# A change to a kernel

A Trainium2 kernel in raw Bass. Each change is traced through the code before it is run; then its result is given, and at the end why.

## The inputs

From the reference program:

~~~python
D_MODEL = 1024
BATCH = 1
SEQ = 512
DEPTH = 1
HEAD_DIM = 64
N_HEADS_A = 8
N_KV_A = 2
N_HEADS_B = 8
N_KV_B = 2
WIDTH_A = N_HEADS_A * HEAD_DIM
WIDTH_B = N_HEADS_B * HEAD_DIM
MIX_WIDTH = WIDTH_A + WIDTH_B
Q_BLOCK = 128
WINDOW = 128
GRID_W = 64
ROPE_THETA = 10000.0
EPS = 1e-6
D_FF = ((8 * D_MODEL + 3 * 256 - 1) // (3 * 256)) * 256
IN_COLS = (N_HEADS_A + 2 * N_KV_A + N_HEADS_B + 2 * N_KV_B) * HEAD_DIM
SPLITS = tuple(int(s) for s in np.cumsum([WIDTH_A, N_KV_A * HEAD_DIM, N_KV_A * HEAD_DIM,
                                           WIDTH_B, N_KV_B * HEAD_DIM])[:])
PLE_DIM = 256
D_POOL = D_MODEL // 2
POOL_WINDOWS = (2, 4, 8, 16)
N_POOL_GROUPS = len(POOL_WINDOWS)
POOL_GROUP_DIM = D_POOL // N_POOL_GROUPS
SB_HEADS = 8
SB_HEAD_DIM = 64
D_SB = SB_HEADS * SB_HEAD_DIM
D_FF_2 = ((8 * D_MODEL // 3 + 255) // 256) * 256
D_IN = D_POOL + 3 * D_SB + 2 * D_MODEL
RMS_EPS = 1e-6
_drawn_inputs = setup_inputs
def setup_inputs(seed=0):
    out = dict(first_inputs(seed))
    for name, value in second_inputs(seed + 1).items():
        if name != "x":
            out[name + "_2"] = value
    return out
def setup_inputs(seed=0):
    import zlib
    import numpy as np
    out = dict(_drawn_inputs(seed))
    spreads = {}
    factors = {'sink_b': 8.0,
     'norm_mix_2': 7.882,
     'pool_scale_2': 8.0,
     'norm_ffn_2': 19.236,
     'norm_ple_2': 64.0,
     'norm_final_2': 7.431,
     'p_2': 3.765,
     'w_ple_gate_2': 5.641,
     'w_ple_proj_2': 3.772}
    for name, (base, spread) in spreads.items():
        noise = np.random.default_rng([zlib.crc32(name.encode()), seed]).standard_normal(out[name].shape)
        drawn = base * np.exp(spread * noise) if base else spread * noise
        out[name] = __import__('jax').numpy.asarray(drawn.astype(out[name].dtype))
    for name, factor in factors.items():
        out[name] = (out[name] * factor).astype(out[name].dtype)
    return out
~~~

## The kernel

This version passes the check below. Parts that the changes do not touch are left out, as marked.

~~~python
D = 1024
S = 512
P = 128
KD = D // P
FF = 2816
KF = FF // P
HD = 64
NH = 8
NB = S // P
EPS = 1e-6
SCALE = HD ** -0.5
POOL_WINDOWS = (2, 4, 8, 16)
PADW = 16
# ... lines 14 to 41 left out
G_SINK = G_QN + 4
G_COLS = G_SINK + NH
C_ID, C_ONE, C_TRI, C_NEG1, C_SMASK = (P * i for i in range(5))
C_INVC = 5 * P
C1_AT = C_INVC + 4 * PADW
C_HONE, C_MASK = C1_AT, C1_AT + 2 * P
C_COSA, C_SINA, C_COSB, C_SINB = (C1_AT + 4 * P + S * i for i in range(4))
C_COLS = C_SINB + S
SINK_AT = 3 * P
ORDER1 = [5, 4, 0, 10, 1, 2, 6, 3, 7, 8, 9, 11]
LATE1 = 9
LATE_ROPE, LATE_TR, LATE_V = {9: 4, 10: 13}, 23, 25
V1 = [5, 11]
NORMED = [4, 0, 1, 2, 3]
ROPED = [c for c in ORDER1 if c not in V1]
# ... lines 57 to 59 left out
STEPS = [(0, 2 * c + n, b, 0, NB) for c in range(NH // 2) for b in range(NB) for n in range(2)] + [
    (1, 2 * c + n, b, max(b - 1, 0), min(b + 2, NB)) for c in range(NH // 2) for b in range(NB) for n in range(2)]
def build(nc, xT, pT, weights, gains, consts, outT):
# ... lines 63 to 70 left out
    with ctx:
        def sb(name, shape, dt=f32, stack=ctx):
            return stack.enter_context(nc.sbuf_tensor(name, shape, dt))
# ... lines 74 to 80 left out
        with ExitStack() as attention:
            sb("w_hi_first", [P, 2, RAW], stack=attention)
            PT3 = sb("PT3", [P, NB, S], stack=attention)
# ... lines 84 to 92 left out
        ident = sb("ident", [P, P])
        ones = sb("ones", [P, P])
        gain = sb("gain", [P, G_COLS])
        stat = sb("stat", [P, 5, NB])
# ... lines 97 to 104 left out
        sqsum = sb("sqsum", [P, S])
        with ExitStack() as shared:
            diag = sb("diag", [P, NB, P], stack=shared)
        factors_sb = sb("factors_sb", [P, S])
        with ExitStack() as lowpart:
            h_lo = sb("h_lo", [P, KD, S], f32r, lowpart)
# ... lines 111 to 113 left out
        h_hi = sb("h_hi", [P, KD, S], f32r)
        with ExitStack() as st:
# ... lines 116 to 120 left out
            QA = sb("QA", [P, NH // 2, S], stack=st)
            QB = sb("QB", [P, NH // 2, S], stack=st)
            KA = sb("KA", [P, 2, S], stack=st)
            KB = sb("KB", [P, 2, S], stack=st)
            prob = sb("prob", [P, 3, S], stack=st)
            VA = sb("VA", [P, NB, P], stack=st)
            VB = sb("VB", [P, NB, P], stack=st)
            with ExitStack() as st2:
                c1 = sb("c1", [P, C_COLS - C1_AT], stack=st2)
            sb("c1_head", [P, C_COSA - C1_AT], stack=st)
            sb("c1_tables", [P, 4 * S], stack=st)
            PT = sb("PT", [P, 2, NB, S], stack=st)
            ysq = sb("ysq", [P, 2, S], stack=st)
            rt = sb("rt", [P, 5, S], stack=st)
# ... lines 135 to 142 left out
        with ExitStack() as st:
            with ExitStack() as st2:
                Q2 = sb("Q2", [P, 4, S], stack=st2)
                K2 = sb("K2", [P, 4, S], stack=st2)
                V2 = sb("V2", [P, NB, S], stack=st2)
# ... lines 148 to 161 left out
            GB = sb("GB", [P, KD, S], stack=st)
            UP = sb("UP", [P, 4, S], stack=st)
            inv_count = sb("inv_count", [P, 4 * PADW], stack=st)
            c2 = sb("c2", [P, 4 * P], f32r, st)
        with ExitStack() as st:
# ... lines 167 to 173 stand in the diff
        gate_ready = sem("gate_ready")
        hi_ready, lo_ready = sem("hi_ready"), sem("lo_ready")
        first_landed = [sem(f"first_landed{q}") for q in range(4)]
        first_hi, first_lo = sem("first_hi"), sem("first_lo")
        wq_landed, wq_hi_ready, wq_lo_ready = (sem(n) for n in ("wq_landed", "wq_hi_ready", "wq_lo_ready"))
        pool_done, pool_out = sem("pool_done"), sem("pool_out")
        group_done = sem("group_done")
        evac_act, evac_dve = sem("evac_act"), sem("evac_dve")
        x_landed = [sem(f"x_landed{i}") for i in range(5)]
        gain_landed, c0_landed, c1_landed, c2_landed, p_landed = (
# ... lines 184 to 192 stand in the diff
                             "pt_ready", "av_done", "ot_ready"))
        z_done, ln_done, sp_ready, sp_masked, cum_done, a_done, av2_done, ob_ready = (
            sem(n) for n in ("z_done", "ln_done", "sp_ready", "sp_masked", "cum_done", "a_done", "av2_done", "ob_ready"))
        c2_ready, sp_hi, sp_lo = sem("c2_ready"), sem("sp_hi"), sem("sp_lo")
        v2tr_done, v2_ready = sem("v2tr_done"), sem("v2_ready")
# ... lines 198 to 223 left out
        class Norm:
            def __init__(self, n, kind, before):
                self.n, self.before = n, before
# ... lines 227 to 243 left out
        n_group_a.r_bank = n_group_a.ss_bank = n_mix_pre.r_bank = n_mix_pre.ss_bank = SIDE_BANK
# ... lines 245 to 275 left out
                USED += [GROUP[phase, j + per - 1] for j in range(0, n, per)]
        assert len(USED) == N_UNITS
        block = ctx.enter_context(nc.Block())
        PT_slots = [PT[:, 0, :, :], PT[:, 1, :, :], w_raw[2][:, :].rearrange("p (k s) -> p k s", k=NB), PT3[:, :, :]]
# ... lines 280 to 285 stand in the diff
            return 4 + (s + 1) % 2
        def out_bank(c):
            return 6 if c < 7 else 5
        def roped_upto(j):
            return sum(c not in V1 for c in ORDER1[:j + 1])
# ... lines 291 to 342 left out
        def _(pool):
            def sum_squares(nm):
                if nm.before is not None:
                    pool.wait_ge(*nm.before.total(1))
                nc.gpsimd.memset(sqsum[:, :], 0.0).then_inc(nm.summed.sem, 1)
                for j in range(nm.sums - 1):
                    pool.wait_ge(*nm.squares(j + 1))
                    pool.wait_ge(*nm.summed(j + 1))
                    nc.gpsimd.tensor_tensor(sqsum[:, :], sqsum[:, :], sq[:, j % 2, :], ALU.add
                                            ).then_inc(nm.summed.sem, 1)
            def zero_masked(t):
                for at in (0, 512, 896, 1024):
                    v = t[:, at:at + P]
                    last = nc.gpsimd.affine_select(out=v, in_=v, compare_op=ALU.is_gt, fill=0.0, base=0,
# ... lines 357 to 363 stand in the diff
                pool.wait_ge(sp_ready, h + 1)
                zero_masked(E2[:, h % 2, :]).then_inc(sp_masked, 1)
            for nm in norms[7:]:
                sum_squares(nm)
        @block.tensor
        def _(pe):
            def mm(out, lhsT, rhs, start=True, stop=True, loose=False):
                return nc.tensor.matmul(out, lhsT, rhs, start=start, stop=stop, skip_group_check=loose)
            def three(bank, slot, t, hi, lo, start, stop):
                whi = (wp_hi if slot is None else w_hi[slot])[:, t * P:(t + 1) * P]
                wlo = (wp_lo if slot is None else w_lo[slot])[:, t * P:(t + 1) * P]
                mm(ps[:, bank, :], whi, hi, start, False)
                mm(ps[:, bank, :], whi, lo, False, False)
                return mm(ps[:, bank, :], wlo, hi, False, stop)
# ... lines 378 to 381 left out
            def group(slot, t0, ks, bank, hi, lo, start=True, stop=True, ready=None, hooks={}):
                for n, k in enumerate(ks):
                    if n in hooks:
                        hooks[n]()
                    if ready is not None:
# ... lines 387 to 390 left out
            def first_units(phase, u, units, ks, hi, lo, readies, before={}, per=2):
                for n, (k, ready) in enumerate(zip(ks, readies)):
                    if n in before:
                        before[n]()
# ... lines 395 to 407 left out
            def parts_of(count):
                return [count(k + 1) for k in KS]
            def unit(phase, u, j0, nchunks, ks, hi, lo, after=None, hooks={}):
                pe.wait_ge(lo_ready, u)
                for c in range(nchunks):
                    wait_bank(phase, j0 + c)
                    group(u % SLOTS, c * len(ks), ks, BANK[phase, j0 + c], hi, lo, hooks=hooks.get(j0 + c, {}))
                    if after:
                        after(j0 + c)
            def total(nm):
                if nm.before is None:
                    pe.wait_ge(c0_landed, 32)
                for src, ready, n in ((sqsum[:, :], nm.summed, nm.n), (sq[:, (nm.n - 1) % 2, :], nm.squares, nm.n)):
                    pe.wait_ge(*ready(n))
                    for b in range(NB):
                        last = mm(ps[:, nm.ss_bank, b:b + 1], src[:, b * P:(b + 1) * P], ones[:, 0:1],
                                  ready is nm.summed and b == 0, True, loose=True)
                last.then_inc(nm.total.sem, 1)
            def wide_total(nm):
                pe.wait_ge(*nm.summed(nm.sums))
# ... lines 428 to 433 stand in the diff
                    pe.wait_ge(*nm.before.factor_used)
                for b in range(NB):
                    last = spread(ps[:, nm.r_bank, b * P:(b + 1) * P], b)
                last.then_inc(nm.factor.sem, 1)
            KS = range(KD)
            def item(j):
                c = ORDER1[j]
                if c in V1:
                    pe.wait_ge(evac_act, EVAC["in1", j][1])
                    for b in range(NB):
                        last = nc.tensor.transpose(ps[:, vee_bank(j), b * P:(b + 1) * P],
                                                   y_of(j)[:, b * P:(b + 1) * P], ident[:, :])
                    last.then_inc(vtr_done, 1)
# ... lines 447 to 462 stand in the diff
                kind, h, b, k0, k1 = STEPS[2 * t]
                c = h // 2
                if t >= 2:
                    pe.wait_ge(exp_done, 2 * t - 2)
                else:
                    pe.wait_ge(evac_act, EVAC["in1", 10 + t][1])
# ... lines 469 to 474 stand in the diff
                    pe.wait_ge(v_ready, 2)
                q, k = (QA, KA) if kind == 0 else (QB, KB)
                w = (k1 - k0) * P
                at = SINK_AT - w if kind else 0
                if kind:
                    pe.wait_ge(sink_ready, 2 * (t - 16) + 2)
                for n in range(2):
                    r = slice(HD * n, HD * n + HD)
                    last = mm(ps[:, (2 * t + n) % 4, at:at + w], q[r, c, b * P:(b + 1) * P],
                              k[r, (c // 2 + n) % 2, k0 * P:k1 * P], True, kind == 0, loose=True)
                if kind:
                    for n in range(2):
                        bank = (2 * t + n) % 4
                        if b:
                            last = mm(ps[:, bank, at:at + P], ident_r[:, :], mask_r[:, 0, :], False, True, loose=True)
                        if b + 1 < NB:
                            last = mm(ps[:, bank, at + w - P:at + w], ident_r[:, :], mask_r[:, 1, :], False, True,
                                      loose=True)
                last.then_inc(s_done, 1)
            first_units("in1", 0, 1, KS, h_hi, h_lo, parts_of(n_mix_pre.lo))
            def beside(j):
                if j == 2:
                    total(n_mix_pre)
                if j == 3:
# ... lines 499 to 506 stand in the diff
                    if c:
                        pe.wait_ge(ot_ready, c)
                    else:
                        pe.wait_ge(hvar_ready, len(NORMED))
                    pe.wait_ge(pt_ready, 8 * (c + 1))
                order = ([(kb, 0, NB) for kb in range(NB)] if 2 * c < NH else
                         [(1, 0, 3), (0, 0, 2), (2, 1, 4), (3, 2, 4)])
                kb, q0, q1 = order[n]
                for g in (2 * c, 2 * c + 1):
                    r, v, kv = HD * (g % 2), (VA if g < NH else VB), (g % NH) // 4
                    part = mm(ps[r:r + HD, out_bank(c), q0 * P:q1 * P], v[:, kb, kv * HD:(kv + 1) * HD],
                              PT_slots[g % 4][:, kb, q0 * P:q1 * P], n == 0, n == len(order) - 1, loose=True)
# ... lines 519 to 521 left out
            for s, (kind, h, b, k0, k1) in enumerate(STEPS):
                if s and s % 2 == 0:
                    scores(s // 2 + 1)
# ... lines 525 to 531 left out
                for kb in range(k0, k1):
                    last = nc.tensor.transpose(ps[:, tr_bank(s), (kb - k0) * P:(kb - k0 + 1) * P],
                                               prob[:, s % 3, (kb - k0) * P:(kb - k0 + 1) * P], ident[:, :])
                last.then_inc(tr_done, 1)
                if s == 0:
                    scores(1)
# ... lines 538 to 547 left out
            first_units("out1", U_OUT1, 2, KS, h_hi, h_lo,
                        [nm.lo(k + 1) for nm in (n_group_a, n_group_b) for k in range(4)],
                        {1: total_group_b, 2: lambda: factor(n_group_b)})
            for u in range(2, UNITS_OUT1):
                unit("out1", U_OUT1 + u, 2 * u, 2, KS, h_hi, h_lo)
# ... lines 553 to 558 left out
            def ple_late(j):
                pe.wait_ge(wl_lo_ready, 1)
                wait_bank("plel", j)
                for k in range(2):
                    whi, wlo = (wl[:, j, part, k * P:(k + 1) * P] for part in range(2))
                    bank = ps[:, BANK["plel", j], :]
                    mm(bank, whi, p_hi[:, k, :], k == 0, False)
                    mm(bank, whi, p_lo[:, k, :], False, False)
                    last = mm(bank, wlo, p_hi[:, k, :], False, k == 1)
                last.then_inc(group_done, 1)
            def ffn(phase, down, u_ff, u_down, nm, mids0, wide):
                if wide:
                    first_units(phase, u_ff, 2, KS, h_hi, h_lo, parts_of(nm.lo), {KD - 1: lambda: wide_total(nm)})
                else:
                    first_units(phase, u_ff, 1, KS, h_hi, h_lo, parts_of(nm.lo))
                    unit(phase, u_ff + 1, 2, 2, KS, h_hi, h_lo, hooks={2: {3: lambda: wide_total(nm)}})
                for u in range(2, UNITS_FF):
                    unit(phase, u_ff + u, 2 * u, 2, KS, h_hi, h_lo)
# ... lines 577 to 594 left out
            def vee(i):
# ... lines 596 to 598 left out
                for b in range(NB):
                    last = nc.tensor.transpose(ps[:, 4 + i % 2, b * P:(b + 1) * P],
                                               hf[:, i % 2, b * P:(b + 1) * P], ident[:, :])
                last.then_inc(v2tr_done, 1)
            first_units("in2", U_IN2, 2, KS, h_hi, h_lo, parts_of(n_mix2.lo), {KD - 1: lambda: wide_total(n_mix2)})
            for u in range(2, 8):
                unit("in2", U_IN2 + u, 2 * u, 2, KS, h_hi, h_lo,
                     after=lambda j: vee(j - 9) if 9 <= j < 13 else None)
            def pool_map(i, bank):
# ... lines 608 to 610 left out
                mm(ps[:, bank, :], wq_hi[:, wt], pl_hi[:, i, :], True, False)
                mm(ps[:, bank, :], wq_hi[:, wt], pl_lo[:, i, :], False, False)
                mm(ps[:, bank, :], wq_lo[:, wt], pl_hi[:, i, :], False, True).then_inc(pool_done, 1)
# ... lines 614 to 637 left out
            def cumulate(h):
# ... lines 639 to 647 left out
                for kb in range(NB):
                    last = mm(Z[:, ZAT[kb]:ZAT[kb] + P], c2[:, 3 * P:4 * P], c2[:, 2 * P:3 * P], False, True,
                              loose=True)
# ... lines 651 to 678 left out
            first_units("out2", U_OUT2, 1, KS, m_hi, m_lo, parts_of(Count(m_lo_ready)))
            for u in range(1, UNITS_OUT2):
                unit("out2", U_OUT2 + u, 2 * u, 2, KS, m_hi, m_lo)
            ffn("ff2", "down2", U_FF2, U_DOWN2, n_ffn2, KF, False)
            first_units("pleg", U_PLEG, 1, KS, h_hi, h_lo, parts_of(n_ple.lo))
            for u in range(1, 4):
                unit("pleg", U_PLEG + u, 2 * u, 2 if u < 3 else 1, KS, h_hi, h_lo,
                     hooks={2: {3: lambda: wide_total(n_ple)}})
            def final_part(i, src):
                for b in (2 * i, 2 * i + 1):
                    last = mm(ps[:, SUM_BANKS[i], b:b + 1], src[:, b * P:(b + 1) * P], ones[:, 0:1],
                              src is sums and b == 2 * i, True, loose=True)
# ... lines 691 to 699 left out
            for i in range(2):
                bank = ps[:, GATE_BANKS[i], half_of(i)]
                for k in KS:
                    t = slice((KD + k) * P, (KD + k + 1) * P)
                    mm(bank, w_hi[slot][:, t], h_hi[:, k, half_of(i)], k == 0, False)
                    mm(bank, w_hi[slot][:, t], h_lo[:, k, half_of(i)], False, False)
                    last = mm(bank, w_lo[slot][:, t], h_hi[:, k, half_of(i)], False, k == KD - 1)
                last.then_inc(half_done, 1)
            sums, square = sqsum[:, :], sq[:, 1, :]
# ... lines 709 to 717 left out
        def _(act):
            n_self = [0]
            def link(ins):
                n_self[0] += 1
                ins.then_inc(act_self, 1)
                act.wait_ge(act_self, n_self[0])
            def af(out, in_, func, **kw):
                return nc.scalar.activation(out, in_, func, **kw)
            def split(u):
                slot, width = u % SLOTS, tiles_of(u)
                act.wait_ge(*landed(u))
                af(w_hi[slot][:, 0:width * P], w_raw[slot][:, 0:width * P], ACT.Copy).then_inc(hi_ready, 1)
# ... lines 730 to 735 left out
            def guess(nm):
                act.wait_ge(*nm.var(1))
                link(af(stat[:, 1, :], stat[:, 0, :], ACT.Ln))
                af(stat[:, 2, :], stat[:, 1, :], ACT.Exp, scale=-0.5).then_inc(nm.guess.sem, 1)
            def high_one(nm, dst, k, n0):
                act.wait_ge(*nm.f32(k + 1))
                af(dst[:, n0 + k, :], hf[:, k % 2, :], ACT.Copy).then_inc(nm.hi.sem, 1)
            def high(nm, dst, n0=0):
                for k in range(nm.n):
                    high_one(nm, dst, k, n0)
            def late_part(nm, name, k):
                af(h_hi[:, k, :], X[:, k, :], ACT.Copy, scale=gcol(name, k)).then_inc(nm.hi.sem, 1)
                square(nm, k, X[:, k, :])
            def wide_guess(nm):
                act.wait_ge(*nm.var(1))
                link(af(hf[:, 1, :], hf[:, 0, :], ACT.Ln, scale=-2.0))
                af(hf[:, 1, :], hf[:, 1, :], ACT.Exp, scale=-0.5).then_inc(nm.guess.sem, 1)
            tables(LN_EXP)
            act.dma_start(gain[:, :], gains[:, :]).then_inc(gain_landed, 16)
            act.dma_start(ident[:, :], consts[:, C_ID:C_ID + P]).then_inc(c0_landed, 16)
            act.dma_start(ones[:, :], consts[:, C_ONE:C_ONE + P]).then_inc(c0_landed, 16)
            act.wait_ge(gain_landed, 16)
            for k in range(KD):
                if k < 2 or k % 2 == 0:
                    act.wait_ge(x_landed[k if k < 2 else k // 2 + 1], 16)
                af(h_hi[:, k, :], X[:, k, :], ACT.Copy, scale=gcol("norm_mix_pre", k)).then_inc(n_mix_pre.hi.sem, 1)
                if k % 2 == 0:
                    act.wait_ge(first_landed[k // 2], 16)
                    af(quarter(w_hi[0], k // 2), quarter(w_raw[0], k // 2), ACT.Copy).then_inc(first_hi, 1)
                if k == 0:
                    act.dma_start(c1[:, :], consts[:, C1_AT:]).then_inc(c1_landed, 16)
# ... lines 767 to 772 left out
            af(p_hi[:, :, :], hf[:, :, :], ACT.Copy).then_inc(p_hi_ready, 1)
            def vee_block(j, b):
                c = ORDER1[j]
                v = af((VA if c == 5 else VB)[:, b, :], ps[:, vee_bank(j), b * P:(b + 1) * P], ACT.Copy,
                       scale=stat[:, 3, b:b + 1])
                if b == NB - 1:
                    v.then_inc(v_ready, 1)
            def finish(j):
                c = ORDER1[j]
                if c in V1:
                    act.wait_ge(vtr_done, V1.index(c) + 1)
                    act.wait_ge(*n_mix_pre.root(1))
                    for b in range(NB):
# ... lines 786 to 793 stand in the diff
                    k = KA if c == 4 else KB
                    act.wait_ge(roped, ROPED.index(c) + 1)
                    for i in range(2):
                        last = af(k[HD * (1 - i):HD * (2 - i), 1, :], k[HD * i:HD * i + HD, 0, :], ACT.Copy)
                    last.then_inc(keys_ready, 1)
            act.wait_ge(c0_landed, 32)
            act.wait_ge(c1_landed, 16)
            af(ident_r[:, :], ident[:, :], ACT.Copy).then_inc(masks_ready, 1)
            af(mask_r[:, :, :], c1[:, C_MASK - C1_AT:C_MASK - C1_AT + 2 * P].rearrange("p (m c) -> p m c", m=2),
               ACT.Copy).then_inc(masks_ready, 1)
            def evacuate(j):
                c = ORDER1[j]
                act.wait_ge(group_done, GROUP["in1", j])
                if j == LATE1:
                    act.wait_ge(p_lo_ready, 1)
                if c in NORMED:
                    n = NORMED.index(c)
                    if n >= 2:
                        act.wait_ge(hsum_done, n - 1)
                    af(ysq[:, n % 2, :], ps[:, BANK["in1", j], :], ACT.Square).then_inc(ysq_ready, 1)
                af(y_of(j), ps[:, BANK["in1", j], :], ACT.Copy).then_inc(evac_act, 1)
# ... lines 815 to 820 stand in the diff
                if j == 1:
                    split(2)
                if j == 2:
                    guess(n_mix_pre)
                    finish(0)
# ... lines 826 to 833 stand in the diff
                act.wait_ge(tr_done, s + 1)
                if c >= 2 and s % 8 == 0:
                    act.wait_ge(av_done, c - 1)
                n = k1 - k0
                af(PT_slots[(2 * c + s % 2) % 4][:, k0:k1, b * P:(b + 1) * P],
                   ps[:, tr_bank(s), 0:n * P].rearrange("p (b c) -> p b c", b=n), ACT.Copy).then_inc(pt_ready, 1)
            def copy_out(c):
                act.wait_ge(av_done, c + 1)
                af(OT[:, c, :], ps[:, out_bank(c), :], ACT.Copy).then_inc(ot_ready, 1)
# ... lines 843 to 845 left out
            for s, (kind, h, b, k0, k1) in enumerate(STEPS):
# ... lines 847 to 850 left out
                at = SINK_AT + 1 - w if kind else 0
                af(prob[:, s % 3, 0:w], ps[:, s % 4, at:at + w], ACT.Exp, bias=nmax[:, s:s + 1],
# ... lines 853 to 861 left out
                if LATE_V <= s < LATE_V + NB:
# ... lines 863 to 867 left out
                if NORM_A_STEP + 10 <= s < NORM_A_STEP + 14:
                    high_one(n_group_a, h_hi, s - (NORM_A_STEP + 10), 0)
# ... lines 870 to 878 left out
            high(n_group_b, h_hi, 4)
            split(U_OUT1 + 2)
            act.wait_ge(wp_landed, 16)
            af(wp_hi[:, 0:RAW // 2], wp_raw[:, 0:RAW // 2], ACT.Copy).then_inc(wp_hi_ready, 1)
            af(wl[:, :, 0, :], wp_raw[:, RAW // 2:RAW].rearrange("p (c x) -> p c x", c=4), ACT.Copy
               ).then_inc(wp_hi_ready, 1)
            for j in range(KD):
                act.wait_ge(group_done, GROUP["out1", j])
                square(n_mix_post, j, ps[:, j % 4, :])
                af(F1[:, j, :], ps[:, j % 4, :], ACT.Copy).then_inc(evac_act, 1)
# ... lines 889 to 891 left out
            def ple_out(phase, j):
                act.wait_ge(group_done, GROUP[phase, j])
                af(PP[:, j + 4 * (phase == "plel"), :], ps[:, BANK[phase, j], :], ACT.Copy).then_inc(evac_act, 1)
# ... lines 895 to 904 left out
            def ffn(phase, u_ff, mids0, nm, wide):
                for i in range(KF // 2):
# ... lines 907 to 911 left out
                    for c in range(2):
                        act.wait_ge(prod_ready, mids0 + 2 * i + 1 + c)
                        af(mid_hi[:, 2 * i + c, :], hf[:, c, :], ACT.Copy).then_inc(prod_hi, 1)
# ... lines 915 to 923 left out
            def down1(j):
                square(n_ffn_post, j, ps[:, j % 2, :])
                af(F[:, j, :], ps[:, j % 2, :], ACT.Copy).then_inc(evac_act, 1)
# ... lines 927 to 940 left out
            def finish_vee(i):
                act.wait_ge(v2tr_done, i + 1)
                af(V2[:, :, i * P:(i + 1) * P], ps[:, 4 + i % 2, :].rearrange("p (b c) -> p b c", b=NB),
                   ACT.Copy).then_inc(v2_ready, 1)
            for u in range(2, 8):
                split(U_IN2 + u + 2)
                if u == 3:
                    act.wait_ge(wq_landed, 16)
                    af(wq_hi[:, :], wq_raw[:, :], ACT.Copy).then_inc(wq_hi_ready, 1)
                if u == 2:
                    act.wait_ge(c2_landed, 32)
                    af(c2[:, 0:3 * P], E2[:, 0, 0:3 * P], ACT.Copy).then_inc(c2_ready, 1)
                    af(c2[:, 3 * P:4 * P], ident[:, :], ACT.Copy).then_inc(c2_ready, 1)
# ... lines 954 to 957 left out
            def copy_ob(c):
                act.wait_ge(av2_done, c + 1)
                af(OB[:, c, :], ps[:, 7, :], ACT.Copy).then_inc(ob_ready, 1)
            def pl_high(i):
                act.wait_ge(pooled, i + 1)
                af(pl_hi[:, i, :], UP[:, i, :], ACT.Copy).then_inc(pl_hi_ready, 1)
# ... lines 964 to 967 left out
            def ya_high(i):
                act.wait_ge(pool_out, i + 1)
                act.wait_ge(group_done, GROUP["in2", 31])
                af(h_hi[:, i, :], UP[:, i, :], ACT.Copy).then_inc(ya_hi, 1)
            act.wait_ge(c2_ready, 2)
            for i in range(NH // 2):
# ... lines 974 to 976 left out
                for n in range(2):
# ... lines 978 to 980 left out
                    af(e, e, ACT.Ln, bias=1.0).then_inc(ln_done, 1)
                for n in range(2):
                    act.wait_ge(sp_masked, 2 * i + n + 1)
                    af(E2_hi[:, n, :], E2[:, n, :], ACT.Copy).then_inc(sp_hi, 1)
# ... lines 985 to 987 left out
                af(A2[:, 0, :], Z2[0], ACT.Exp).then_inc(a_done, 1)
                act.wait_ge(cum_done, 2 * i + 2)
                af(A2[:, 1, :], Z2[1], ACT.Exp).then_inc(a_done, 1)
# ... lines 991 to 994 left out
            def yb_high(i):
                act.wait_ge(ob_ready, i + 1)
                act.wait_ge(group_done, GROUP["in2", 31])
                af(h_hi[:, 4 + i, :], OB[:, i, :], ACT.Copy).then_inc(yb_hi, 1)
# ... lines 999 to 1010 left out
            for j in range(KD):
                act.wait_ge(merged, j + 1)
                af(m_hi[:, j, :], GB[:, j, :], ACT.Copy).then_inc(m_hi_ready, 1)
# ... lines 1014 to 1047 left out
            def half_guess(i):
                b = slice(2 * i, 2 * i + 2)
                act.wait_ge(*n_final.var(i + 1))
                link(af(stat[:, 1, b], stat[:, 0, b], ACT.Ln))
                af(stat[:, 2, b], stat[:, 1, b], ACT.Exp, scale=-0.5).then_inc(n_final.guess.sem, 1)
# ... lines 1053 to 1065 left out
        def _(dve):
# ... lines 1067 to 1071 left out
            def link(ins):
                dve.wait_ge(dve_self, mark(ins))
            def tt(out, a, b, op):
                return nc.vector.tensor_tensor(out, a, b, op)
            def ts(out, a, s1, op0, s2=None, op1=None):
                return (nc.vector.tensor_scalar(out, a, s1, s2, op0, op1) if op1 is not None
                        else nc.vector.tensor_scalar(out, a, s1, None, op0))
            def stt(out, a, s, b, op0, op1):
                return nc.vector.scalar_tensor_tensor(out=out, in0=a, scalar=s, in1=b, op0=op0, op1=op1)
# ... lines 1081 to 1087 left out
            def refine(out, v, r0):
                link(stt(out, v, -0.5, r0, ALU.mult, ALU.mult))
                link(tt(out, out, r0, ALU.mult))
                return stt(out, out, 1.5, r0, ALU.add, ALU.mult)
            def variance(nm, width=D):
                dve.wait_ge(*nm.total(1))
                ts(stat[:, 0, :], ps[:, nm.ss_bank, 0:NB], 1.0 / width, ALU.mult, EPS, ALU.add
                   ).then_inc(nm.var.sem, 1)
            def wide_factors(nm):
                dve.wait_ge(*nm.total(1))
                ts(hf[:, 0, :], ps[:, nm.ss_bank, :], -0.5 / D, ALU.mult, -0.5 * EPS, ALU.add).then_inc(nm.var.sem, 1)
                dve.wait_ge(*nm.guess(1))
                link(tt(hf[:, 0, :], hf[:, 0, :], hf[:, 1, :], ALU.mult))
                link(tt(hf[:, 0, :], hf[:, 0, :], hf[:, 1, :], ALU.mult))
                stt(factors_sb[:, :], hf[:, 0, :], 1.5, hf[:, 1, :], ALU.add, ALU.mult).then_inc(nm.f32.sem, 1)
                dve.wait_ge(*nm.f32(1))
            def factors(nm):
                dve.wait_ge(*nm.guess(1))
                refine(stat[:, 3, :], stat[:, 0, :], stat[:, 2, :]).then_inc(nm.root.sem, 1)
            def apply_one(nm, src, name, dst_hi, dst_lo, k, n0):
                if k < nm.n:
# ... lines 1109 to 1112 left out
                    stt(hf[:, k % 2, :], src[:, k, :], gcol(name, k), ps[:, nm.r_bank, :], ALU.mult, ALU.mult
# ... lines 1114 to 1121 left out
            def late_low(nm, name, k):
                dve.wait_ge(*nm.hi(k + 1))
                stt(h_lo[:, k, :], X[:, k, :], gcol(name, k), h_hi[:, k, :].bitcast(f32), ALU.mult, ALU.subtract
                    ).then_inc(nm.lo.sem, 1)
            def scaled(bank, out, scale=None):
                if scale is None:
                    return tt(out, bank, factors_sb[:, :], ALU.mult)
                return stt(out, bank, scale, factors_sb[:, :], ALU.mult, ALU.mult)
            def apply_post(nm, f, name, added, late, late_name, u_split):
                dve.wait_ge(*nm.factor(1))
                for k in range(KD + 1):
                    if k < KD:
# ... lines 1134 to 1136 left out
                        stt(step, f[:, k, :], gcol(name, k), ps[:, R_BANK, :], ALU.mult, ALU.mult
# ... lines 1138 to 1140 left out
                    if k < KD:
                        dve.wait_ge(*nm.f32(k + 1))
                        tt(X[:, k, :], X[:, k, :], step, ALU.add).then_inc(x_new[0], 1)
# ... lines 1144 to 1150 left out
                        ).then_inc(first_lo, 1)
            split(1)
            dve.wait_ge(p_hi_ready, 1)
            low(p_lo[:, :, :], hf[:, :, :], p_hi[:, :, :]).then_inc(p_lo_ready, 1)
            split(2)
# ... lines 1156 to 1164 stand in the diff
                dve.wait_ge(*n_mix_pre.factor(1))
                for at in (C_COSB - C1_AT, C_SINB - C1_AT):
                    last = tt(c1[:, at:at + S], c1[:, at:at + S], ps[:, SIDE_BANK, :], ALU.mult)
                last.then_inc(n_mix_pre.f32.sem, 1)
# ... lines 1169 to 1174 stand in the diff
                    return
                normed, key = c in NORMED, c in (4, 10)
                cos, sin = (at - C1_AT for at in ((C_COSA, C_SINA) if normed else (C_COSB, C_SINB)))
# ... lines 1178 to 1205 stand in the diff
                if part == 0:
                    dve.wait_ge(evac_act, EVAC["in1", j][1])
                    late_marks[j] = mark(swapped(crossed, y_of(j)))
                elif part == 1:
                    stt(straight, y_of(j), SCALE, c1[:, C_COSB - C1_AT:C_COSB - C1_AT + S], ALU.mult, ALU.mult)
                elif part == 2:
                    dve.wait_ge(dve_self, late_marks[j])
                    late_marks[j] = mark(stt(crossed, crossed, SCALE, c1[:, C_SINB - C1_AT:C_SINB - C1_AT + S],
                                             ALU.mult, ALU.mult))
                else:
                    dve.wait_ge(dve_self, late_marks[j])
# ... lines 1217 to 1224 stand in the diff
                    split(j // 2 + 2)
                if j == 2:
                    scale_tables()
            def negmax(s):
# ... lines 1229 to 1232 left out
                at, end = (SINK_AT - (k1 - k0) * P, SINK_AT + 1) if kind else (0, S)
                nc.vector.tensor_reduce(nmax[:, s:s + 1], ps[:, s % 4, at:end], AX.X, ALU.max,
# ... lines 1235 to 1238 left out
            for s, (kind, h, b, k0, k1) in enumerate(STEPS):
                w = (k1 - k0) * P
                dve.wait_ge(exp_done, s + 1)
                if s + 4 < 64 and STEPS[s + 4][0]:
                    at = G_SINK + STEPS[s + 4][1]
                    nc.vector.tensor_copy(ps[:, s % 4, SINK_AT:SINK_AT + 1], gain[:, at:at + 1]).then_inc(sink_ready, 1)
                link(nc.vector.reciprocal(rden[:, s:s + 1], den[:, s:s + 1]))
                ts(prob[:, s % 3, 0:w], prob[:, s % 3, 0:w], rden[:, s:s + 1], ALU.mult).then_inc(pn_ready, 1)
                negmax(s + 2)
                for j, at in LATE_ROPE.items():
                    for part in range(4):
                        if s == at + 2 * part:
# ... lines 1251 to 1255 left out
                if NORM_A_STEP + 9 <= s < NORM_A_STEP + 14:
                    apply_one(n_group_a, OT[:, 0:4, :], "group_norm_a", h_hi, h_lo, s - (NORM_A_STEP + 9), 0)
            variance(n_group_b, 4 * P)
            factors(n_group_b)
            apply(n_group_b, OT[:, 4:8, :], "group_norm_b", h_hi, h_lo, 4)
# ... lines 1261 to 1271 left out
            def ffn(phase, u_ff, mids0, nm, wide):
                wide_factors(nm)
                for i in range(KF // 2):
# ... lines 1275 to 1281 left out
                    for c in range(2):
# ... lines 1283 to 1288 left out
                        tt(hf[:, c, :], hf[:, c, :], sq[:, c, :], ALU.mult).then_inc(prod_ready, 1)
# ... lines 1290 to 1300 left out
            def chunk2(j):
# ... lines 1302 to 1304 left out
                dst = (K2[:, j, :] if j < 4 else Q2[:, j - 4, :] if j < 8 else hf[:, j % 2, :] if j < 12 else
                       UP[:, j - 12, :] if j < 16 else (GA if j < 24 else GB)[:, j % 8, :])
                scaled(ps[:, BANK["in2", j], :], dst, SCALE if 4 <= j < 8 else None).then_inc(evac_dve, 1)
# ... lines 1308 to 1317 left out
            def pool_group(g):
# ... lines 1319 to 1322 left out
                while step < w:
                    dst = hf[:, n % 2, :]
                    nc.vector.tensor_copy(dst[:, 0:step], src[:, 0:step])
                    link(tt(dst[:, step:S], src[:, step:S], src[:, 0:S - step], ALU.add))
                    src, step, n = dst, 2 * step, n + 1
                tmp = hf[:, n % 2, 0:PADW]
                link(tt(tmp, src[:, 0:PADW], inv_count[:, g * PADW:(g + 1) * PADW], ALU.mult))
                tt(u[:, 0:PADW], tmp, u[:, 0:PADW], ALU.subtract)
                stt(u[:, PADW:S], src[:, PADW:S], 1.0 / w, u[:, PADW:S], ALU.mult, ALU.subtract
# ... lines 1332 to 1336 left out
            def softplus(h):
                dve.wait_ge(ln_done, h + 1)
                e = E2[:, h % 2, :]
                stt(e, Z2[h % 2], 0.0, e, ALU.max, ALU.add).then_inc(sp_ready, 1)
# ... lines 1341 to 1358 left out
            for j in range(4):
                dve.wait_ge(ya_hi, j + 1)
                low(h_lo[:, j, :], UP[:, j, :], h_hi[:, j, :]).then_inc(ya_lo, 1)
            for i in range(4):
                dve.wait_ge(yb_hi, i + 1)
                low(h_lo[:, 4 + i, :], OB[:, i, :], h_hi[:, 4 + i, :]).then_inc(yb_lo, 1)
            for j in range(KD):
                dve.wait_ge(sig_ready, j // 2 + 1)
                dve.wait_ge(group_done, GROUP["bra", j])
                tt(GA[:, j, :], GA[:, j, :], ps[:, j % 4, :], ALU.mult).then_inc(evac_dve, 1)
                if j % 4 == 3:
                    split(U_BRA + j // 4 + 2)
            for j in range(KD):
                dve.wait_ge(sig_ready, 4 + j // 2 + 1)
                dve.wait_ge(group_done, GROUP["brb", j])
                tt(GB[:, j, :], GB[:, j, :], ps[:, j % 4, :], ALU.mult).then_inc(evac_dve, 1)
                dve.wait_ge(evac_dve, EVAC["brb", j][1])
                tt(GB[:, j, :], GB[:, j, :], GA[:, j, :], ALU.add).then_inc(merged, 1)
# ... lines 1377 to 1380 left out
            for j in range(KD):
                dve.wait_ge(group_done, GROUP["out2", j])
                tt(X[:, j, :], X[:, j, :], ps[:, j % 4, :], ALU.add).then_inc(evac_dve, 1)
# ... lines 1384 to 1389 left out
            for j in range(KD):
# ... lines 1391 to 1393 left out
                tt(X[:, j, :], X[:, j, :], ps[:, j % 2, :], ALU.add).then_inc(evac_dve, 1)
# ... lines 1395 to 1403 left out
            def gate_out(j):
                dve.wait_ge(gate_ready, j + 1)
                link(tt(hf[:, j % 2, :], hf[:, j % 2, :], PP[:, j, :], ALU.mult))
                tt(X[:, j, :], X[:, j, :], hf[:, j % 2, :], ALU.add).then_inc(x_new[1], 1)
# ... lines 1408 to 1418 left out
            def half_gate_out(i):
# ... lines 1420 to 1422 left out
                tt(X[:, KD - 1, h], X[:, KD - 1, h], hf[:, 1, h], ALU.add).then_inc(half_added, 1)
            def half_variance(i):
                b = slice(2 * i, 2 * i + 2)
                dve.wait_ge(*n_final.total(i + 1))
                ts(stat[:, 0, b], ps[:, SUM_BANKS[i], b], 1.0 / D, ALU.mult, EPS, ALU.add).then_inc(n_final.var.sem, 1)
            def half_factors(i):
                b = slice(2 * i, 2 * i + 2)
                dve.wait_ge(*n_final.guess(i + 1))
                refine(stat[:, 3, b], stat[:, 0, b], stat[:, 2, b]).then_inc(n_final.root.sem, 1)
            def half_apply(i, k0, k1):
                dve.wait_ge(*n_final.factor(i + 1))
                for k in range(k0, k1):
                    stt(OUT[:, k, half_of(i)], X[:, k, half_of(i)], gcol("norm_final_2", k),
                        ps[:, FACTOR_BANKS[i], 0:HALF], ALU.mult, ALU.mult).then_inc(out_ready, 1)
# ... lines 1437 to 1476 left out
def pack(ts, per):
    import numpy as np
    ts = ts.reshape(-1, per, P, P).transpose(0, 2, 1, 3).reshape(-1, P, per * P)
# ... lines 1480 to 1527 left out
~~~

## The check

Each version is built for the chip and then run in the instruction-level simulator with its race detector on. The run must end, and the outputs must be finite and agree with the reference within bounds. A version can fail by a data race, a semaphore race, a deadlock, NaN or inf, wrong values, a read of memory that it has not written, or a refusal by the build. The simulator fills memory that was never written with NaN and refuses most reads of bytes that still belong to an earlier tile.

## Change 1, to the kernel above

~~~diff
--- before.py
+++ after.py
@@ -167,7 +167,7 @@
             OUT = sb("OUT", [P, KD, S], stack=st)
         ps = ctx.enter_context(nc.psum_tensor("ps", [P, 8, S], f32))
         R_BANK, SS_BANK, STEP_BANK = 4, 5, 6
-        EPS_BANK, HSUM_BANK, SIDE_BANK = 3, 6, 7
+        SPREAD_BANK, HSUM_BANK, SIDE_BANK = 3, 6, 7
         raw_landed = [sem(f"raw_landed{i}") for i in range(SLOTS)]
         wp_landed, wp_hi_ready, wp_lo_ready, wl_lo_ready = (
             sem(n) for n in ("wp_landed", "wp_hi_ready", "wp_lo_ready", "wl_lo_ready"))
@@ -184,9 +184,9 @@
             sem(n) for n in ("gain_landed", "c0_landed", "c1_landed", "c2_landed", "p_landed"))
         p_hi_ready, p_lo_ready = sem("p_hi_ready"), sem("p_lo_ready")
         dve_self, act_self = sem("dve_self"), sem("act_self")
-        ysq_ready, hsum_done, hvar_ready, hguess_ready, v_ready, eps_diag, eps_ready = (
+        ysq_ready, hsum_done, hvar_ready, hguess_ready, hroot_ready, hwide_ready, hspread, v_ready = (
             sem(n) for n in ("ysq_ready", "hsum_done", "hvar_ready", "hguess_ready",
-                             "v_ready", "eps_diag", "eps_ready"))
+                             "hroot_ready", "hwide_ready", "hspread", "v_ready"))
         vtr_done, roped, keys_ready = sem("vtr_done"), sem("roped"), sem("keys_ready")
         masks_ready, s_done, nmax_ready, exp_done, pn_ready, tr_done, pt_ready, av_done, ot_ready = (
             sem(n) for n in ("masks_ready", "scores_done", "negmax_ready", "exp_done", "prob_normed", "transposed",
@@ -280,6 +280,9 @@
         y_last = [sq[:, 1, :], hf[:, 0, :], hf[:, 1, :], sq[:, 0, :]]
         def y_of(j):
             return PP[:, j, :] if j < KD else y_last[j - KD]
+        def head_stat(i, n):
+            return rt[:, 4, 32 * n + 8 * i:32 * n + 8 * i + 8]
+        eps_columns = rt[:, 4, S - 8:S]
         def vee_bank(j):
             return 4 if j < LATE1 else SIDE_BANK
         def tr_bank(s):
@@ -357,7 +360,6 @@
                                                    pattern=[[1, P]], channel_multiplier=-1)
                 return last
             sum_squares(n_mix_pre)
-            pool.wait_ge(hvar_ready, len(NORMED))
             for nm in norms[1:7]:
                 sum_squares(nm)
             for h in range(NH):
@@ -428,6 +430,14 @@
                 mm(ps[:, nm.ss_bank, :], ones[:, :], sqsum[:, :]).then_inc(nm.total.sem, 1)
             def spread(out, b):
                 return nc.tensor.transpose(out, stat[:, 3, b:b + 1].to_broadcast([P, P]), ident[:, :])
+            def spread_heads(n):
+                pe.wait_ge(hwide_ready, n + 1)
+                if n:
+                    pe.wait_ge(roped, ROPED.index(NORMED[n - 1]) + 1)
+                for b in range(NB):
+                    last = nc.tensor.transpose(ps[:, SPREAD_BANK, b * P:(b + 1) * P],
+                                               rt[:, 2 + n % 2, b * P:(b + 1) * P], ident[:, :])
+                last.then_inc(hspread, 1)
             def factor(nm):
                 pe.wait_ge(*nm.root(1))
                 if nm.before is not None:
@@ -447,16 +457,15 @@
                     return
                 if c in NORMED:
                     n = NORMED.index(c)
-                    if n:
-                        pe.wait_ge(hvar_ready, n)
-                    else:
+                    if n == 0:
                         pe.wait_ge(c1_landed, 16)
                     pe.wait_ge(ysq_ready, n + 1)
-                    mm(ps[:, HSUM_BANK, :], c1[:, C_HONE - C1_AT:C_HONE - C1_AT + P], ysq[:, n % 2, :]
-                       ).then_inc(hsum_done, 1)
-            def eps_row():
-                pe.wait_ge(eps_diag, 1)
-                mm(ps[:, EPS_BANK, :], ones[:, :], rt[:, 4, :]).then_inc(eps_ready, 1)
+                    at = C_HONE - C1_AT
+                    for b in range(NB):
+                        o = 8 * n + 2 * b
+                        last = mm(ps[:, HSUM_BANK, o:o + 2], ysq[:, n % 2, b * P:(b + 1) * P], c1[:, at:at + P:HD],
+                                  n == 0 and b == 0, True, loose=True)
+                    last.then_inc(hsum_done, 1)
             def scores(t):
                 if t >= 32:
                     return
@@ -469,6 +478,8 @@
                 if kind == 0 and b == 0:
                     pe.wait_ge(roped, roped_upto(ORDER1.index(c)))
                     pe.wait_ge(keys_ready, 1)
+                if t == 1:
+                    pe.wait_ge(roped, ROPED.index(NORMED[-1]) + 1)
                 if t == 16:
                     pe.wait_ge(roped, len(ROPED))
                     pe.wait_ge(keys_ready, 2)
@@ -499,8 +510,10 @@
                     factor(n_mix_pre)
                 for i in (0, 1) if j == 2 else (j - 1,) if j <= LATE1 else ():
                     item(i)
+                if j >= 2 and j - 2 <= LATE1 and ORDER1[j - 2] in NORMED:
+                    spread_heads(NORMED.index(ORDER1[j - 2]))
             for u in range(1, UNITS_IN1):
-                unit("in1", u, 2 * u, 2, KS, h_hi, h_lo, after=beside, hooks={3: {3: eps_row}, 11: {4: lambda: scores(0)}})
+                unit("in1", u, 2 * u, 2, KS, h_hi, h_lo, after=beside, hooks={11: {4: lambda: scores(0)}})
             pe.wait_ge(v_ready, 1)
             def weighted(c, n):
                 if n == 0:
@@ -786,8 +799,16 @@
                         vee_block(j, b)
                 elif c in NORMED:
                     act.wait_ge(hvar_ready, NORMED.index(c) + 1)
-                    link(af(rt[:, 3, :], rt[:, 2, :], ACT.Ln))
-                    af(rt[:, 3, :], rt[:, 3, :], ACT.Exp, scale=-0.5).then_inc(hguess_ready, 1)
+                    n = NORMED.index(c)
+                    link(af(head_stat(1, n), head_stat(0, n), ACT.Ln))
+                    af(head_stat(2, n), head_stat(1, n), ACT.Exp, scale=-0.5).then_inc(hguess_ready, 1)
+            def widen(j):
+                n = NORMED.index(ORDER1[j])
+                act.wait_ge(hroot_ready, n + 1)
+                if n >= 2:
+                    act.wait_ge(hspread, n - 1)
+                af(rt[:, 2 + n % 2, :].rearrange("p (c h) -> p c h", h=HD),
+                   head_stat(3, n).unsqueeze(2).to_broadcast([P, 2 * NB, HD]), ACT.Copy).then_inc(hwide_ready, 1)
             def swap_keys(j):
                 c = ORDER1[j]
                 if c in (4, 10):
@@ -815,6 +836,8 @@
             for j in range(11):
                 if j in (3, 5, 7, 9):
                     split(j // 2 + 2)
+                if j >= 2 and ORDER1[j - 2] in NORMED:
+                    widen(j - 2)
                 evacuate(j)
                 if j == 10:
                     split(UNITS_IN1 + 1)
@@ -826,8 +849,8 @@
                     finish(1)
                 if 3 <= j <= LATE1:
                     finish(j - 1)
-                if 3 <= j <= LATE1:
-                    swap_keys(j - 2)
+                if 4 <= j <= LATE1:
+                    swap_keys(j - 3)
             def copy_pt(s):
                 kind, h, b, k0, k1 = STEPS[s]
                 c = s // 8
@@ -1156,9 +1179,8 @@
             dve.wait_ge(c0_landed, 32)
             variance(n_mix_pre)
             dve.wait_ge(*n_mix_pre.var(1))
-            for b in range(NB):
-                last = ts(rt[:, 4, b * P:(b + 1) * P], ident[:, :], stat[:, 0, b:b + 1], ALU.mult, EPS, ALU.mult)
-            last.then_inc(eps_diag, 1)
+            for n in range(2):
+                ts(eps_columns[:, n:8:2], stat[:, 0, :], EPS, ALU.mult)
             factors(n_mix_pre)
             dve.wait_ge(c1_landed, 16)
             def scale_tables():
@@ -1169,6 +1191,11 @@
                 dve.wait_ge(*n_mix_pre.f32(1))
             def swapped(out, y):
                 return nc.vector.stream_shuffle(out, y, PARTNER)
+            def finish_normed(j):
+                c = ORDER1[j]
+                dve.wait_ge(hspread, NORMED.index(c) + 1)
+                dst, scale = (KA[:, 0, :], 1.0) if c == 4 else (QA[:, c, :], SCALE)
+                stt(dst, y_of(j), scale, ps[:, SPREAD_BANK, :], ALU.mult, ALU.mult).then_inc(roped, 1)
             def rope(j):
                 c = ORDER1[j]
                 if c in V1:
@@ -1178,28 +1205,30 @@
                 at = G_KN if key else G_QN
                 scale, scale_rot = ((gain[:, at:at + 1], gain[:, at + 2:at + 3]) if normed else
                                     (1.0, 1.0) if key else (SCALE, SCALE))
-                i_roped = ROPED.index(c)
-                if i_roped:
-                    dve.wait_ge(roped, i_roped)
+                before = ORDER1[j - 1] if ORDER1[j - 1] in NORMED else None
+                if before is None and j > 1:
+                    dve.wait_ge(roped, ROPED.index(c))
                 straight, crossed = rt[:, 0, :], rt[:, 1, :]
                 if normed:
-                    dve.wait_ge(hsum_done, NORMED.index(c) + 1)
-                    stt(rt[:, 2, :], ps[:, HSUM_BANK, :], 1.0 / HD, sqsum[:, :], ALU.mult, ALU.add
+                    n = NORMED.index(c)
+                    dve.wait_ge(hsum_done, n + 1)
+                    stt(head_stat(0, n), ps[:, HSUM_BANK, 8 * n:8 * n + 8], 1.0 / HD, eps_columns, ALU.mult, ALU.add
                         ).then_inc(hvar_ready, 1)
                 dve.wait_ge(evac_act, EVAC["in1", j][1])
                 m = mark(swapped(crossed, y_of(j)))
                 stt(straight, y_of(j), scale, c1[:, cos:cos + S], ALU.mult, ALU.mult)
                 dve.wait_ge(dve_self, m)
                 link(stt(crossed, crossed, scale_rot, c1[:, sin:sin + S], ALU.mult, ALU.mult))
+                if before is not None:
+                    finish_normed(j - 1)
                 out = y_of(j)
-                dst = ((KA if normed else KB)[:, 0, :] if key else (QA[:, c, :] if normed else QB[:, c - 6, :]))
                 if not normed:
+                    dst = KB[:, 0, :] if key else QB[:, c - 6, :]
                     tt(dst, straight, crossed, ALU.add).then_inc(roped, 1)
                     return
                 link(tt(out, straight, crossed, ALU.add))
-                dve.wait_ge(hguess_ready, NORMED.index(c) + 1)
-                link(refine(rt[:, 4, :], rt[:, 2, :], rt[:, 3, :]))
-                stt(dst, out, 1.0 if key else SCALE, rt[:, 4, :], ALU.mult, ALU.mult).then_inc(roped, 1)
+                dve.wait_ge(hguess_ready, n + 1)
+                refine(head_stat(3, n), head_stat(0, n), head_stat(2, n)).then_inc(hroot_ready, 1)
             def late_rope(j, part):
                 i_roped = ROPED.index(ORDER1[j])
                 straight, crossed = rt[:, 0, :], rt[:, 1, :]
@@ -1217,8 +1246,6 @@
                     tt(QB[:, ORDER1[j] - 6, :], straight, crossed, ALU.add).then_inc(roped, 1)
                     dve.wait_ge(roped, i_roped + 1)
             late_marks = {}
-            dve.wait_ge(eps_ready, 1)
-            link(nc.vector.tensor_copy(sqsum[:, :], ps[:, EPS_BANK, :]))
             for j in range(1, LATE1):
                 rope(j)
                 if j % 2 == 0:
~~~

### Trace

1. Hunks in order.
 - EPS_BANK becomes SPREAD_BANK (bank 3); HSUM stays bank 6.
 - Semaphores eps_diag and eps_ready go; hroot_ready, hwide_ready and hspread come.
 - `head_stat(i, n)` takes 8 columns of rt[:,4], `eps_columns` its last 8.
 - Pool loses `wait_ge(hvar_ready, len(NORMED))`.
 - PE gains `spread_heads`. Head sums become `[128, 2]` matmuls at columns 8n+2b of bank 6, and the `hvar_ready, n` wait goes.
 - `scores(1)` gains a roped wait; `eps_row` and its hook go.
 - ACT's `finish` works on 8 columns, `widen` is new, and swap_keys moves from j-2 to j-3.
 - DVE fills eps_columns, `finish_normed` is deferred into the next rope, and the copy into sqsum goes.

2. Order of chunks. ORDER1 gives j=1 (c=4, n=0), j=2 (c=0, n=1), j=4 (c=1, n=2), j=5 (c=2, n=3), j=7 (c=3, n=4) as normed. ROPED is [4,0,10,1,2,6,3,7,8,9].
 `finish_normed(j-1)` runs in rope 2, 3, 5, 6 and 8, so all five are finished.
 Roped counts: rope 2 gives 1; rope 3 gives 2, 3; rope 5 gives 4; rope 6 gives 5, 6; rope 8 gives 7, 8.
 Rope 4 waits for 3 and rope 7 for 6, and late_rope's index 8 matches. Consumers by ROPED.index + 1 therefore get the right producer.

3. Layout and values. `head_stat` reaches at most 128+24+8 = 160, clear of 504:512.
 Matmul b, n puts `ysq[block b].T @ c1[:, at:at+P:HD]` (columns 0 and 64) into 8n+2b+h, tokens on partitions.
 `eps_columns[:, n:8:2]` gets stat[:,0,b]·EPS at 2b+n, the same index. `widen` writes column (2b+h)·64+d, and the block transpose turns this into partition h·64+d, token along the free axis, which is what `stt(dst, y_of(j), scale, ps[SPREAD_BANK])` multiplies. The values agree with the old row form.
 Is eps_columns complete before rope(1) reads it? The linked refine steps in `factors` come later on the same in-order engine and are waited on, which closes it.

4. Accumulation bits of bank 6. Only n=0, b=0 has start True. It clears the whole bank; later outputs go to fresh columns whose bits are clear, so they overwrite. The Trainium skill's PSUM page states this for disjoint columns. Stale values do not enter.

5. Can it deadlock? First trip: beside(3) runs factor, item(2), spread_heads(0). The last waits hwide_ready 1, from widen(1) at ACT j=3, which waits hroot_ready 1 from rope(1); that needs hguess_ready 1 from finish(1) at ACT j=2. None of these needs PE beyond beside(2) and factor's input.
 Rope(2) needs hspread 1 (beside(3)) and hguess 2 (finish(2), after evacuate(3), whose group precedes beside(3)).
 Middle: beside(6) runs item(5), then spread n=2, needing hroot 3 from rope(4) and roped 2 from rope(3). Rope(4) needs hsum 3, issued in beside(5). It proceeds.
 Last: spread n=4 in beside(9) needs hroot 5 from rope(7), whose hsum 5 comes in beside(8); roped 5 comes from rope(6). Unit 5 needs split(5) after rope(6). swap_keys(1) at ACT j=4 wants roped 1, from rope(2). No cycle.

6. Reuse of new buffers. rt[:, 2+n%2]: widen n≥2 waits hspread n-1, which is the spread of n-2. Closed. Bank 3: spread n waits for finish_normed of n-1, and `scores(1)` (banks 2, 3) waits roped 7, the finish of j=7. The in1 bank table is left out, so whether a group uses bank 3 is not visible.
 ysq slots: evacuate n≥2 waits hsum_done n-1. Closed.

7. Pool without its wait: the removed wait guarded sqsum while it held the eps row. DVE now adds eps_columns instead, and nothing printed in the ropes reads sqsum. `nm.before.total(1)` orders the memset after the PE read of n_mix_pre, provided n_group_a's `before` is n_mix_pre; that constructor call is left out.

8. Bank 6 without `pe.wait_ge(hvar_ready, n)`. DVE reads with `stt(head_stat(0, n), ps[:, HSUM_BANK, 8 * n:8 * n + 8], ...)`. PE writes columns 8(n+1).. of the same bank, all 128 partitions. Bytes are disjoint, but the PSUM page forbids two engines in one bank and quadrant at once, disjoint columns included, and asks for guards by bank. What else orders read n before write n+1?
 - n=1, item(2) in beside(3): PE has waited for ysq_ready 2 (ACT evacuate(2), which precedes finish(1) and its hvar wait) and for root(1), signalled by `factors` before rope(1). spread_heads(0), which would carry hvar 1, comes after item(2). lo_ready 1 is from split(1), earlier still. Nothing shown orders rope(1)'s read.
 - n=2, item(4) in beside(5): spread 0 and 1 already ran, carrying hvar 2. Ordered.
 - n=3, item(5) in beside(6): spread n=2 follows item(5). ysq_ready 4 comes from evacuate(5), before finish(4). lo_ready 3 is split(3), after rope(2). Rope(4)'s read stays unordered.
 - n=4, item(7) in beside(8): spread n=3 in beside(7) carries hvar 4. Ordered.
 So two pairs, n=0/1 and n=2/3, are left without an edge.

9. Could wait_bank supply the edge? It waits on evacuations of earlier in1 groups. evacuate(3) does follow finish(1) and widen(1) on ACT, but group 3 precedes beside(3) and evacuate(3) waits for group 3, so the edge cannot reach item(2). For item(5), the edge would need evacuate(6) or finish(4), and evacuate(6) waits for group 6 itself. The gap stands.

10. How likely is overlap in time? After root, DVE needs only c1_landed and hsum_done 1 for an 8-column read, while PE does four transposes before item(2). Group 6, with 24 matmuls, runs before item(5). Actual collision is timing dependent; absence of ordering is not.

11. Operand legality: the stt inputs are one PSUM and one SBUF tensor; ACT reads a broadcast SBUF operand; the transposes are fp32 into PSUM. Nothing is refused.

12. Weighing: values, counts and progress hold. The one fault found is the unordered DVE read and PE write in bank 6, first between rope(1) and item(2), then between rope(4) and item(5). If conflicts are judged by bank, this is met as a data race. If only shared bytes or actual overlap counted, the version would probably pass. The forecast is the bank conflict, with real doubt.

Verdict before the run: it fails with a data race (chance of passing: 42 in 100).

### Result

The version failed with a data race.

~~~text
PsumBankConflict: PSUM bank conflict (core 0): PE WRITE(ps) and the earlier DVE READ(ps) both use PSUM bank 6, partitions 0-31, and nothing orders them: the earlier instruction is DVE instruction #22 and engine PE is only synchronized with DVE instructions through #21.
Prior Instruction I-8572 : DVE TensorScalarPtr wait:S[hsum_done]>=1 out=[dt.float32@rt_set+2048:[[2560, 128], [1, 8]]] in=[dt.float32@ps_set+3072:[[4096, 128], [1, 8]], 0.015625, dt.float32@rt_set+2552:[[2560, 128], [1, 8]]] op0=AluOpType.mult reverse0=False op1=AluOpType.add reverse1=False apply_transpose=False is_tensor_scalar_addr=False is_scalar_tensor_tensor=True is_tensor_tensor_scan=False negate_second_output=False  update:S[hvar_ready]++1
Current Instruction I-714 :  PE Matmult wait:S[ysq_ready]>=2 out=[dt.float32@ps_set+3080:[[4096, 128], [1, 2]]] in=[dt.float32@c1_set:[[2560, 128], [64, 2]], dt.float32@ysq_set+512:[[1024, 128], [1, 128]]] start_tensor_calc=False stop_tensor_calc=True tile_size=(128, 128) tile_position=(0, 0) 
~~~

## Trying a fix

Step 8 found this fault. In the message, I-8572 is rope(1)'s eight-column read on DVE, #22, and I-714 is item(2)'s first matmul into bank 6 at byte 3080; PE knows DVE only through #21. The wait on `hvar_ready` must return, covering item(5) too.

~~~diff
--- before.py
+++ after.py
@@ -458,5 +458,7 @@
                 if c in NORMED:
                     n = NORMED.index(c)
-                    if n == 0:
+                    if n:
+                        pe.wait_ge(hvar_ready, n)
+                    else:
                         pe.wait_ge(c1_landed, 16)
                     pe.wait_ge(ysq_ready, n + 1)
~~~

Each head-sum write now follows the previous DVE read of bank 6. The new waits close no cycle: rope(1) needs only the head sum from beside(2), and rope(4) needs the spread from beside(4) and the sum from beside(5), all earlier on PE than the waiting item. The remaining risk is a fault that stopping here hid, chiefly bank 3, whose in1 use is unprinted, or the removed Pool wait. Chance of passing: 84 in 100.

The patched version passed the check.

The run confirms the order on bank 6; the patched version was not run on a chip. The patch cures the fault and gives up only a head sum's freedom to start before the previous read. For n=2 and n=4 the order already existed.

"at byte 3080" is false: 3080 counts float32 elements, 6·512+8. "needs only the head sum" leaves out what DVE waits for before it reaches rope(1): `variance` waits for `total(n_mix_pre)`, likewise in beside(2).

## Why change 1 failed

The deciding rule is on the Trainium skill's PSUM page: guard by bank and quadrant, not by address. Before the change, `pe.wait_ge(hvar_ready, n)` in `item` held each head sum back until DVE had read the previous one.

By that page, an overlap in time on a chip raises `PSUM_COLLISION` and mostly spoils the read. Whether these two would overlap there is not run.

The trace in hindsight. The forecast was right. Step 8 decided it, and steps 9 and 10 kept it open. The result settles the doubt in step 12 whether disjoint columns count: the checker judges by bank. The second pair of step 8 is not named by the message; in the patched version the restored wait covers it as well, with n=3.

Step 9 rested on `wait_bank`, whose body is left out, and steps 6 and 7 named the in1 bank table and the constructor call of n_group_a as left out. The message confirms that nothing unseen orders the first pair.

To carry over. When a change drops a wait because each matmul now writes its own columns, check every other engine's reads and writes of that PSUM bank: disjoint columns of one bank and quadrant still need an ordering edge, and a later wait on the same engine does not supply it.
